# A change to a kernel

A Trainium2 kernel in raw Bass for eight cores. Each change is traced through the code before it is run; then its result is given, and at the end why.

## The inputs

From the reference program:

~~~python
D_MODEL = 1024
BATCH = 4
SEQ = 4096
DEPTH = 1
CHUNK = 64
N_META = 16
Q_BLOCK = 128
D_CONV = 512
CONV_WIDTH = 31
N_HEADS = 8
QK_NOPE = 64
QK_ROPE = 32
V_HEAD = 64
D_ATTN = N_HEADS * V_HEAD
Q_LORA = 384
KV_LORA = 256
ROPE_THETA = 10000.0
D_MIX = D_CONV + D_ATTN
D_IN = 2 * D_CONV + Q_LORA + KV_LORA + QK_ROPE
D_FF = 2816
FFN_CONV_WIDTH = 3
EPS = 1e-6
NEG = -1e30
def setup_inputs(seed: int = 0) -> dict:
    key = jax.random.key(seed)
    ks = jax.random.split(key, 24)
    f32 = jnp.float32
    def nrm(k, shape, scale):
        return jax.random.normal(k, shape, f32) * scale
    def gain(k, shape):
        return 1.0 + 0.02 * jax.random.normal(k, shape, f32)
    L = DEPTH
    return {
        'x': jax.random.normal(ks[0], (BATCH, SEQ, D_MODEL), f32),
        'meta_tokens': nrm(ks[1], (N_META, D_MODEL), 1.0),
        'mix_norm_g': gain(ks[2], (L, D_MODEL)),
        'w_in': nrm(ks[3], (L, D_MODEL, D_IN), D_MODEL ** -0.5),
        'q_norm_g': gain(ks[4], (L, Q_LORA)),
        'w_uq': nrm(ks[5], (L, Q_LORA, N_HEADS * (QK_NOPE + QK_ROPE)), Q_LORA ** -0.5),
        'kv_norm_g': gain(ks[6], (L, KV_LORA)),
        'w_ukv': nrm(ks[7], (L, KV_LORA, N_HEADS * (QK_NOPE + V_HEAD)), KV_LORA ** -0.5),
        'conv_w': nrm(ks[8], (L, CONV_WIDTH, D_CONV), CONV_WIDTH ** -0.5),
        'conv_b': nrm(ks[9], (L, D_CONV), 0.02),
        'conv_ln_g': gain(ks[10], (L, D_CONV)),
        'conv_ln_b': nrm(ks[11], (L, D_CONV), 0.02),
        'conv_out_g': gain(ks[12], (L, D_CONV)),
        'attn_out_g': gain(ks[13], (L, D_ATTN)),
        'w_out': nrm(ks[14], (L, D_MIX, D_MODEL), D_MIX ** -0.5),
        'ffn_norm_g': gain(ks[15], (L, D_MODEL)),
        'w_ffn_up': nrm(ks[16], (L, D_MODEL, 2 * D_FF), D_MODEL ** -0.5),
        'ffn_conv_w': nrm(ks[17], (L, FFN_CONV_WIDTH, 2 * D_FF), FFN_CONV_WIDTH ** -0.5),
        'ffn_conv_b': nrm(ks[18], (L, 2 * D_FF), 0.02),
        'w_ffn_down': nrm(ks[19], (L, D_FF, D_MODEL), D_FF ** -0.5),
        'final_norm_g': gain(ks[20], (D_MODEL,)),
    }
~~~

## The kernel

This version passes the check below. Parts that the changes do not touch are left out, as marked.

~~~python
import numpy as np
import ml_dtypes
from contextlib import ExitStack
import concourse.bass as bass
import concourse.mybir as mybir
from concourse.bass_utils import run_bass_kernel_spmd
F32 = mybir.dt.float32
BF = mybir.dt.bfloat16
AF = mybir.ActivationFunctionType
ALU = mybir.AluOpType
D = 1024
NWIN = 2080
HALO = 32
# ... lines 14 to 19 stand in the diff
SCALE = 96 ** -0.5
NEGM = -30000.0
UPAD = 30
V_GOUT = 0
V_CW = 8
V_CB = V_CW + 124
V_LG = V_CB + 4
V_LB = V_LG + 4
# ... lines 28 to 34 stand in the diff
        self.lo = lo
        self.hi = hi
        self.n = 0
# ... lines 38 to 43 left out
    def up(self, name, shape, dt=F32):
        sz = self._size(shape, dt)
        off = self.lo
        self.lo += sz
        assert self.lo <= self.hi, ("SBUF overflow", name, self.lo, self.hi)
        self.n += 1
        return self.nc.alloc_sbuf_tensor_at("%s_%d" % (name, self.n), list(shape), dt, offset=off)
# ... lines 51 to 56 left out
def blocks_of(n, bs=128):
    return [(r, min(bs, n - r)) for r in range(0, n, bs)]
def build():
    nc = bass.Bass("TRN2", target_bir_lowering=False)
    es = ExitStack()
    def dram(name, shape, dt=F32, out=False):
        return nc.dram_tensor(name, list(shape), dt, kind="ExternalOutput" if out else "ExternalInput")
    xw_d = dram("xw", [NWIN, D])
# ... lines 65 to 70 left out
    maskq_d = dram("maskq", [9, NWIN], BF)
    ident_d = dram("ident", [128, 128], BF)
    vecs_d = dram("vecs", [128, NV])
    gin_d = dram("gin", [128, D])
    gq_d = dram("gq", [128, 384])
    gkv_d = dram("gkv", [128, 256])
    gffn_d = dram("gffn", [128, D])
    gfin_d = dram("gfin", [128, D])
    win_d = dram("win", [128, 8, 1696])
    wuq_d = dram("wuq", [128, 3, 768])
    wk_d = dram("wk", [128, 2, 512])
    wv_d = dram("wv", [128, 2, 512])
    wout_d = dram("wout", [128, 8, D])
# ... lines 84 to 101 stand in the diff
    ckvnT = A.up("ckvnT", [128, 2, NK], BF)
    krotT = A.up("krotT", [32, NK], BF)
    cqnT = A.up("cqnT", [128, 3, NWIN], BF)
# ... lines 105 to 107 left out
    mark_lat = A.lo
    diag = A.up("diag", [128, 4, 31, 128], BF)
    uT = A.up("uT", [128, 4, UPAD + NWIN], BF)
    mark1 = A.lo
    win = A.up("win", [128, 8, 1696], BF)
    gin = A.up("gin", [128, D])
# ... lines 114 to 118 left out
    junk = A.up("junk", [128, D], BF)
    junku = A.up("junku", [128, 384], BF)
    nbs = [A.up("nb%d" % i, [128, D], BF) for i in range(2)]
# ... lines 122 to 127 left out
    A.lo = mark1
    y_sb = A.up("y_sb", [128, 4, 512])
    ybf = A.up("ybf", [128, 4, 512], BF)
    ysq = A.up("ysq", [128, 4, 512], BF)
# ... lines 132 to 137 stand in the diff
    Vt = A.up("Vt", [128, 33, 8, 65], BF)
    KTs = [A.up("KT%d" % i, [128, NK], BF) for i in range(2)]
# ... lines 140 to 142 left out
    qbf = [A.up("qbf%d" % i, [128, 768], BF) for i in range(2)]
    csq3 = A.up("csq3", [128, 17, 128])
# ... lines 145 to 164 stand in the diff
    for g in range(4):
        for bi, (r0, nb) in enumerate(blocks_of(512)):
            B1.append((xp_d, g * 512 + r0, nb, r0, g, g * 512 + r0, None, g * 4 + bi, None))
    B1.append((meta_d, 0, NMETA, 0, 4, NPRE, None, 16, None))
    B1.append((xw_d, 0, HALO, 0, 5, None, 0, None, 0))
    for g in range(4):
        for bi, (r0, nb) in enumerate(blocks_of(512)):
            B1.append((xw_d, HALO + g * 512 + r0, nb, r0, 6 + g, KOWN + g * 512 + r0, HALO + g * 512 + r0,
# ... lines 173 to 191 left out
    GL = []
# ... lines 193 to 259 left out
        for (c0, n) in key_tiles:
# ... lines 261 to 285 left out
    for u, un in enumerate(U3):
# ... lines 287 to 293 left out
        if un[0] != "E":
            slot[u] = len(slot_user)
            slot_user.append(u)
# ... lines 297 to 302 left out
    s_ocp = sem("o_copied")
    s_orc = sem("o_reciprocal")
# ... lines 305 to 356 stand in the diff
        e.dma_start(gin[:], gin_d.ap()).then_inc(s_gains, 16)
        e.dma_start(gq[:], gq_d.ap()).then_inc(s_gains, 16)
# ... lines 359 to 361 left out
        for b, (src, row, nb, r0, g, kcol, wcol, ck, cq) in enumerate(B1):
            if b >= 3:
                e.wait_ge(s_nb, b - 2)
            e.dma_start(xts[b % 3][:nb], src.ap()[row:row + nb, :]).then_inc(s_x[b % 3], 16)
# ... lines 366 to 373 left out
        for n in range(16):
            if n >= 2:
                e.wait_ge(s_wout, n - 1)
            kc, hf = n // 2, n % 2
            e.dma_start(wstage[n % 2][:], wout_d.ap()[:, kc, hf * 512:(hf + 1) * 512]).then_inc(s_wst[n % 2], 16)
        for (s, v) in END3:
# ... lines 380 to 401 stand in the diff
            e.dma_start(wuq[:, kc, :], wuq_d.ap()[:, kc, :], max_dma_last_dim=8192).then_inc(s_w3, 16)
        for kc in range(2):
            e.dma_start(wk[:, kc, :], wk_d.ap()[:, kc, :], max_dma_last_dim=8192).then_inc(s_w3, 16)
            e.dma_start(wv[:, kc, :], wv_d.ap()[:, kc, :], max_dma_last_dim=8192).then_inc(s_w3, 16)
        for (s, v) in END1 + END2:
            e.wait_ge(s, v)
        e.memset(rden[:], 0.0).then_inc(s_mem3, 1)
# ... lines 409 to 429 stand in the diff
        for t in range(STEPS1):
            b = t - 7
            if 0 <= b < NB1:
                nb = B1[b][2]
                for n in units_of(b):
                    _, kind, k = U1[n]
# ... lines 436 to 439 left out
                    if kind == "kv":
                        e.transpose(psb[:, tb, 0:nb], latkv[k % 2][:nb, 0:128], ident[:nb, :nb])
                        e.transpose(psb[:, tb, 128:128 + nb], latkv[k % 2][:nb, 128:256], ident[:nb, :nb])
                        e.transpose(psb[0:32, tb, 256:256 + nb], krot_sb[k % 2][:nb, 0:32], ident[:nb, :nb]).then_inc(s_pltr, 1)
                    else:
                        e.transpose(psb[:, tb, 0:nb], latq[k % 2][:nb, 0:128], ident[:nb, :nb])
                        e.transpose(psb[:, tb, 128:128 + nb], latq[k % 2][:nb, 128:256], ident[:nb, :nb])
                        e.transpose(psb[:, tb, 256:256 + nb], latq[k % 2][:nb, 256:384], ident[:nb, :nb]).then_inc(s_pltr, 1)
            if t in glu_at:
                m = glu_at[t]
                g, i, wcol, ntok, _ = GL[m]
# ... lines 451 to 456 left out
                for kc in range(8):
                    mm = e.matmul(ps[:, 7, 0:ntok], win[:, kc, 512 + i * 128:512 + (i + 1) * 128], nT[:, kc, 0:ntok], start=(kc == 0), stop=(kc == 7))
                mm.then_inc(s_pglu, 1)
            b = t - 5
            if 0 <= b < NB1:
                nb, r0, g = B1[b][2], B1[b][3], B1[b][4]
# ... lines 463 to 488 left out
        for ti, (c0, n) in enumerate(C2):
# ... lines 490 to 510 left out
        for bi, (c0, nk) in enumerate(key_blocks):
# ... lines 512 to 540 left out
    def pe_stage3b(e):
# ... lines 542 to 545 left out
        for t in range(len(U3) + 11):
# ... lines 547 to 555 left out
            if u in gidx:
                _, h, qc, nq, grp, first, last = U3[u]
# ... lines 558 to 563 left out
                for i, (kc0, nk, K, bi, qo) in enumerate(grp):
                    mm = e.matmul(ps[0:65, 6, qo:nq], Vt[:nk, bi, h, :], PTs[g % 2][:nk, i, qo:nq],
                                  start=(first and i == 0), stop=(last and i == len(grp) - 1))
                mm.then_inc(s_pv, 1)
            u = t
            if u in slot:
                r = slot[u]
                b0 = 2 * (r % 3)
# ... lines 572 to 577 left out
                if u in kidx:
                    _, h, c0, n = U3[u]
                    for kc in range(2):
                        mm = e.matmul(ps[0:64, b0, 0:n], wk[:, kc, h * 64:(h + 1) * 64], ckvnT[:, kc, c0:c0 + n], start=(kc == 0), stop=(kc == 1))
                    mm.then_inc(s_pk, 1)
                else:
                    _, h, qc, nq, grp, first, last = U3[u]
                    if first:
                        e.wait_ge(s_kcp, 9 * (h + 1))
# ... lines 587 to 669 stand in the diff
            b = t - 8
            if 0 <= b < NB1:
                nb, kcol, wcol = B1[b][2], B1[b][5], B1[b][6]
                for n in units_of(b):
                    tb = 2 + n % 2
                    e.wait_ge(s_pltr, n + 1)
                    if U1[n][1] == "kv":
                        src = psb[:, tb, 0:256].rearrange("p (k t) -> p k t", k=2)[:, :, 0:nb]
                        e.activation(ckvnT[:, :, kcol:kcol + nb], src, AF.Copy)
                        e.activation(krotT[0:32, kcol:kcol + nb], psb[0:32, tb, 256:256 + nb], AF.Copy).then_inc(s_latT, 1)
                    else:
                        src = psb[:, tb, 0:384].rearrange("p (k t) -> p k t", k=3)[:, :, 0:nb]
                        e.activation(cqnT[:, :, wcol:wcol + nb], src, AF.Copy).then_inc(s_latT, 1)
# ... lines 683 to 690 left out
            if 0 <= b < NB1:
                nb = B1[b][2]
                for n in units_of(b):
                    w = 256 if U1[n][1] == "kv" else 384
                    e.wait_ge(s_plat, n + 1)
                    e.activation(junku[:nb, 0:w], ps[:nb, 4 + n % 2, 0:w], AF.Square, accum_out=statu[:nb, 3 * n + 0:3 * n + 1]).then_inc(s_usq, 1)
                    e.wait_ge(s_usq, n + 1)
                    e.activation(statu[:nb, 3 * n + 1:3 * n + 2], statu[:nb, 3 * n + 0:3 * n + 1], AF.Sqrt, bias=EPS, scale=1.0 / w).then_inc(s_urt, 1)
            b = t - 4
            if 0 <= b < NB1:
                nb, r0, g = B1[b][2], B1[b][3], B1[b][4]
# ... lines 702 to 718 left out
    def act_stage2(e):
# ... lines 720 to 722 left out
        for ti, (c0, n) in enumerate(C2):
# ... lines 724 to 739 left out
            for i in range(4):
                k = ti * 4 + i
                e.wait_ge(s_t2, k + 1)
                e.activation(swT[:, i, c0:c0 + n], tmp2[k % 2][:, 0:n], AF.Silu, bias=vecs[:, V_LB + i:V_LB + i + 1],
                             scale=vecs[:, V_LG + i:V_LG + i + 1]).then_inc(s_sw, 1)
    def act_stage3a(e):
# ... lines 746 to 748 left out
        for bi, (c0, nk) in enumerate(key_blocks):
            e.wait_ge(s_pv0, bi + 1)
            src = ps[:nk, 6 + bi % 2, :].rearrange("p (h d) -> p h d", h=8)
            e.activation(Vt[:nk, bi, :, 0:64], src, AF.Copy).then_inc(s_v, 1)
        for t in range(17 + 3):
            bi = t - 3
            if bi >= 0:
                c0, nb = win_blocks[bi]
                e.wait_ge(s_pqt, bi + 1)
                src = psb[0:96, 4 + bi % 2, :].rearrange("p (h t) -> p h t", h=8)[:, :, 0:nb]
                e.activation(QT[0:96, :, c0:c0 + nb], src, AF.Copy).then_inc(s_qt, 1)
            bi = t - 1
            if 0 <= bi < 17:
                c0, nb = win_blocks[bi]
                for half in range(2):
                    e.wait_ge(s_pq, 2 * bi + half + 1)
                    if bi >= 2:
                        e.wait_ge(s_pqt, bi - 1)
                    src = ps[:nb, 2 * (bi % 2) + half, 0:384].rearrange("p (h d) -> p h d", h=4)
                    dst = qbf[bi % 2][:nb, half * 384:(half + 1) * 384].rearrange("p (h d) -> p h d", h=4)
                    e.activation(dst[:, :, 0:64], src[:, :, 0:64], AF.Copy).then_inc(s_qn, 1)
    def act_stage3b(e):
        for u, un in enumerate(U3):
            if un[0] != "G":
                continue
            _, h, qc, nq, grp, first, last = un
            g = gidx[u]
            gs, nk, qo = len(grp), grp[0][1], grp[0][4]
            b0 = 2 * (slot[u] % 3)
            e.wait_ge(s_qk, g + 1)
# ... lines 779 to 852 stand in the diff
        e.wait_ge(s_ident, 16)
        glu_at = {gl[4] + 1: m for m, gl in enumerate(GL)}
        for t in range(STEPS1):
            if t in glu_at:
                m = glu_at[t]
                g, i, wcol, ntok, _ = GL[m]
                e.wait_ge(s_sig, m + 1)
                e.tensor_tensor(uT[:, i, UPAD + wcol:UPAD + wcol + ntok], ps[:, 6, 0:ntok], sig_sb[m % 2][:, 0:ntok], ALU.mult).then_inc(s_glu, 1)
            b = t - 6
            if 0 <= b < NB1:
                nb, ck, cq = B1[b][2], B1[b][7], B1[b][8]
                for n in units_of(b):
                    _, kind, k = U1[n]
                    bank = 4 + n % 2
                    e.wait_ge(s_urt, n + 1)
                    e.reciprocal(statu[:nb, 3 * n + 2:3 * n + 3], statu[:nb, 3 * n + 1:3 * n + 2]).then_inc(s_urc, 1)
                    e.wait_ge(s_urc, n + 1)
                    if kind == "kv":
# ... lines 871 to 877 left out
                        e.tensor_tensor(rtmp[:nb, 0, :], x1, cos, ALU.mult).then_inc(s_rope, 1)
                        e.tensor_tensor(rtmp[:nb, 1, :], x2, sin, ALU.mult).then_inc(s_rope, 1)
                        e.wait_ge(s_rope, 6 * k + 2)
                        e.tensor_tensor(kr[:nb, 0:16], rtmp[:nb, 0, :], rtmp[:nb, 1, :], ALU.subtract).then_inc(s_rope, 1)
                        e.tensor_tensor(rtmp[:nb, 2, :], x2, cos, ALU.mult).then_inc(s_rope, 1)
                        e.tensor_tensor(rtmp[:nb, 3, :], x1, sin, ALU.mult).then_inc(s_rope, 1)
                        e.wait_ge(s_rope, 6 * k + 5)
                        e.tensor_tensor(kr[:nb, 16:32], rtmp[:nb, 2, :], rtmp[:nb, 3, :], ALU.add).then_inc(s_rope, 1)
# ... lines 886 to 909 left out
        for ti, (c0, n) in enumerate(C2):
# ... lines 911 to 933 left out
    def dve_stage3a(e):
# ... lines 935 to 941 left out
        for bi in range(17):
            c0, nb = win_blocks[bi]
            for half in range(2):
# ... lines 945 to 960 left out
                e.tensor_tensor(dst[:, :, 80:96], t[2], t[3], ALU.add).then_inc(s_qr, 1)
    def dve_stage3b(e):
        for t in range(len(U3) + 11):
            u = t - 10
            if u in eidx:
                _, h, qc, nq = U3[u]
# ... lines 967 to 969 left out
                e.tensor_tensor(oT[po:po + 64, h // 2, qc:qc + nq], osbs[n % 2][0:64, 0:nq], ps[0:64, 7, 0:nq], ALU.mult).then_inc(s_omul, 1)
            u = t - 5
            if u in eidx:
                _, h, qc, nq = U3[u]
# ... lines 974 to 979 left out
                e.reciprocal(rden[64:65, 0:nq], osbs[n % 2][64:65, 0:nq]).then_inc(s_orc, 1)
            u = t - 4
            if u in eidx:
                _, h, qc, nq = U3[u]
                n = eidx[u]
                e.wait_ge(s_pv, sum(1 for x in gidx if x < u))
# ... lines 986 to 989 left out
            if u in kidx:
                _, h, c0, n = U3[u]
                e.wait_ge(s_pk, kidx[u] + 1)
# ... lines 993 to 1083 stand in the diff
        block.tensor(pe_program)
        block.scalar(act_program)
        block.vector(dve_program)
# ... lines 1087 to 1090 left out
def _prep_shared(inp):
# ... lines 1092 to 1094 left out
    sh["ident"] = np.eye(128, dtype=np.float32).astype(ml_dtypes.bfloat16)
    vecs = np.zeros((128, NV), np.float32)
# ... lines 1097 to 1119 left out
    wup = f(inp["w_ffn_up"])[0].reshape(8, 128, 2, 22, 128)
# ... lines 1121 to 1191 left out
~~~

## The check

Each version is built for the chip and then run in the instruction-level simulator with its race detector on. The run must end, and the outputs must be finite and agree with the reference within bounds. A version can fail by a data race, a semaphore race, a deadlock, NaN or inf, wrong values, a read of memory that it has not written, or a refusal by the build. The simulator fills memory that was never written with NaN and refuses most reads of bytes that still belong to an earlier tile.

## Change 1, to the kernel above

~~~diff
--- before.py
+++ after.py
@@ -14,6 +14,8 @@
 NOWN = 2048
 NPRE = 2048
 NMETA = 16
+SEG = 512
+SEGW = SEG + 2
 NK = NPRE + NMETA + NOWN
 KOWN = NPRE + NMETA
 EPS = 1e-6
@@ -28,7 +30,6 @@
 V_FW = V_LB + 4
 V_FB = V_FW + 132
 NV = V_FB + 44
-FFN_MACROS = [[(32, 510), (542, 173)], [(715, 510), (1225, 173)], [(1398, 510), (1908, 172)]]
 class Arena:
     def __init__(self, nc, lo=16512, hi=229344):
         self.nc = nc
@@ -84,18 +85,21 @@
     wup_d = dram("wup", [22, 128, 8, 256])
     wdn_d = dram("wdn", [128, 22, D])
     out_d = dram("out", [NOWN, D], out=True)
+    h1_d = nc.dram_tensor("h1_spill", [NOWN, D], F32, kind="Internal")
     A = Arena(nc)
     ident = A.up("ident", [128, 128], BF)
     onesm = A.up("onesm", [128, 128], BF)
     onecol = A.up("onecol", [128, 1], BF)
     onesf = A.up("onesf", [128, 64], F32)
     vecs = A.up("vecs", [128, NV])
-    swT = A.up("swT", [128, 4, NWIN], BF)
     stat1 = A.up("stat1", [128, 34 * 3])
     statu = A.up("statu", [128, 50 * 3])
     statc = A.up("statc", [128, 18 * 6])
     statf = A.up("statf", [128, 18 * 3])
     statd = A.up("statd", [128, 18 * 3])
+    mhalf = A.up("mhalf", [128, 4])
+    mark_swT = A.lo
+    swT = A.up("swT", [128, 4, NWIN], BF)
     ps = es.enter_context(nc.psum_tensor("ps", [128, 8, 512], F32))
     psb = ps.bitcast(BF)
     mark_persist = A.lo
@@ -132,6 +136,7 @@
     stat = A.up("stat", [128, 3, 512])
     tmp2 = [A.up("tmp2_%d" % i, [128, 512]) for i in range(2)]
     A.lo = mark_lat
+    top_hi = A.hi
     wout = A.down("wout", [128, 8, D], BF)
     oT = A.down("oT", [128, 4, NWIN], BF)
     QT = A.up("QT", [128, 8, NWIN], BF)
@@ -145,20 +150,29 @@
     rt3 = A.up("rt3", [128, 4, 4, 16])
     wstage = [A.up("wst%d" % i, [128, 512]) for i in range(2)]
     A.lo = mark_persist
+    A.hi = top_hi
     gfin = A.up("gfin", [128, D])
+    nT2 = A.up("nT2", [128, 8, 4, SEGW], BF)
+    wups = [A.up("wup%d" % i, [128, 8, 256], BF) for i in range(4)]
+    mark_act = A.lo
+    actT = A.up("actT", [128, 22, 4, SEG], BF)
+    wdn = A.up("wdn", [128, 22, D], BF)
+    A.lo = mark_act
     gffn = A.up("gffn", [128, D])
-    wdn = A.up("wdn", [128, 22, D], BF)
-    h1 = A.up("h1", [128, 6, D])
-    nT2 = A.up("nT2", [128, 8, 688], BF)
-    actT = A.up("actT", [128, 22, 688], BF)
-    wups = [A.up("wup%d" % i, [128, 8, 256], BF) for i in range(2)]
-    xt5 = [A.up("xt5_%d" % i, [128, D]) for i in range(2)]
+    xt5 = [A.up("xt5_%d" % i, [128, D]) for i in range(3)]
+    h1s = [A.up("h1_%d" % i, [128, D]) for i in range(3)]
     sqs = [A.up("sq5_%d" % i, [128, 4, 128], BF) for i in range(2)]
     junk5 = A.up("junk5", [128, D], BF)
-    n2t = A.up("n2", [128, D], BF)
-    accs = [A.up("acc%d" % i, [128, 512]) for i in range(4)]
-    sgs = [A.up("sg%d" % i, [128, 512]) for i in range(2)]
-    outs = A.up("outs", [128, D])
+    n2s = [A.up("n2_%d" % i, [128, D], BF) for i in range(2)]
+    A.lo = mark_swT
+    accs = [[A.up("acc%d_%d" % (i, z), [128, SEG]) for z in range(2)] for i in range(3)]
+    sgs = [A.up("sg%d" % i, [128, SEG]) for i in range(2)]
+    A.lo = nT2_lo = mark_persist + 4096
+    h1r = [A.up("h1r%d" % i, [128, D]) for i in range(3)]
+    outs = [A.up("outs%d" % i, [128, D]) for i in range(2)]
+    junk6 = A.up("junk6", [128, D], BF)
+    exa = [A.up("exa%d" % z, [128, 22, 4, 2]) for z in range(2)]
+    ext = A.up("ext", [128, 22, 4, 2])
     def sem(name):
         return es.enter_context(nc.semaphore(name))
     B1 = []
@@ -305,52 +319,43 @@
     s_obc = sem("o_broadcast")
     s_omul = sem("o_scaled")
     END3 = [(s_omul, NE), (s_pv, NG), (s_exp, NG), (s_kcp, 72), (s_wout, 16), (s_qt, 17), (s_v, 33)]
-    BL, UP, DN = [], [], []
-    for mi, macro in enumerate(FFN_MACROS):
-        o = 0
-        hs = 0
-        bl, offs = [], []
-        for si, (s, n) in enumerate(macro):
-            offs.append(o)
-            for (r0, nb) in blocks_of(n + 2):
-                bl.append((mi, s, s - 2 + r0, nb, o + r0, hs))
-                hs += 1
-            o += n + 2
-        BL.append(bl)
-        UP.append([(j, si, offs[si], n) for j in range(22) for si, (s, n) in enumerate(macro)])
-    NBL = [len(bl) for bl in BL]
-    blo = [sum(NBL[:i]) for i in range(4)]
+    F1B = [(HALO - 2, 2)] + [(HALO + b * 128, 128) for b in range(16)]
+    NF1 = len(F1B)
+    UPU = [(j, k) for j in range(22) for k in range(4)]
     s_gains5 = sem("gains5_loaded")
-    s_actz = sem("actT_zeroed")
+    s_mhalf = sem("minus_half_set")
     s_sq5 = sem("mix_squared")
     s_pst = sem("mix_sums")
-    s_cst = sem("mix_sums_copied")
-    s_crt = sem("mix_root")
+    s_cst = sem("mix_means")
     s_crc = sem("mix_rstd")
-    s_x5 = [sem("x5_loaded%d" % i) for i in range(2)]
+    s_x5 = [sem("x5_loaded%d" % i) for i in range(3)]
     s_pmix = sem("mix_product")
     s_h = sem("h_steps")
     s_hsq = sem("h_squared")
-    s_hrt = sem("h_root")
+    s_hms = sem("h_mean")
     s_hrc = sem("h_rstd")
     s_n2 = sem("h_normed")
     s_pn2 = sem("n2_transposed")
     s_nT2 = sem("nT2_copied")
-    s_wup = [sem("wup_loaded%d" % i) for i in range(2)]
+    s_spill = sem("h_spilled")
+    s_wup = [sem("wup_loaded%d" % i) for i in range(4)]
     s_wdn = sem("wdn_loaded")
     s_pup = sem("up_product")
+    s_pux = sem("up_tail_product")
     s_acc = sem("up_biased")
     s_tap = sem("up_taps")
     s_sg = sem("up_silu")
     s_act = sem("up_gated")
+    s_ext = sem("up_tail_steps")
+    s_exs = sem("up_tail_silu")
+    s_h1r = [sem("h_reloaded%d" % i) for i in range(3)]
     s_pdn = sem("down_product")
     s_dadd = sem("down_added")
     s_dsq = sem("down_squared")
-    s_drt = sem("down_root")
+    s_dms = sem("down_mean")
     s_drc = sem("down_rstd")
     s_dout = sem("down_out")
     s_out = sem("out_stored")
-    NOUT = blo[3]
     def sp_program(e):
         e.dma_start(ident[:], ident_d.ap()).then_inc(s_ident, 16)
         e.dma_start(vecs[:], vecs_d.ap()).then_inc(s_vecs, 16)
@@ -380,22 +385,34 @@
             e.wait_ge(s, v)
         e.dma_start(gfin[:], gfin_d.ap()).then_inc(s_gains5, 16)
         e.dma_start(gffn[:], gffn_d.ap()).then_inc(s_gains5, 16)
-        for mi in range(3):
-            for k, (_, s, tok0, nb, col, hs) in enumerate(BL[mi]):
-                n = blo[mi] + k
-                if n >= 2:
-                    e.wait_ge(s_h, 4 * (n - 1))
-                e.dma_start(xt5[n % 2][:nb], xw_d.ap()[tok0:tok0 + nb, :]).then_inc(s_x5[n % 2], 16)
-            for k, (_, s, tok0, nb, col, hs) in enumerate(BL[mi]):
-                n = blo[mi] + k
-                lo = max(tok0, s)
+        for t in range(NF1 + 2):
+            if t < NF1:
+                tok0, nb = F1B[t]
+                if t >= 3:
+                    e.wait_ge(s_h, 4 * (t - 2))
+                e.dma_start(xt5[t % 3][:nb], xw_d.ap()[tok0:tok0 + nb, :]).then_inc(s_x5[t % 3], 16)
+            n = t - 2
+            if n >= 1:
+                e.wait_ge(s_h, 4 * (n + 1))
+                e.dma_start(h1_d.ap()[(n - 1) * 128:n * 128, :], h1s[n % 3][:]).then_inc(s_spill, 16)
+        e.wait_ge(s_pup, 88)
+        e.wait_ge(s_pux, 22)
+        e.wait_ge(s_spill, 16 * 16)
+        for t in range(16 + 2):
+            if t < 16:
+                if t >= 3:
+                    e.wait_ge(s_dout, t - 2)
+                e.dma_start(h1r[t % 3][:], h1_d.ap()[t * 128:(t + 1) * 128, :]).then_inc(s_h1r[t % 3], 16)
+            n = t - 2
+            if n >= 0:
                 e.wait_ge(s_dout, n + 1)
-                e.dma_start(out_d.ap()[lo - HALO:tok0 + nb - HALO, :], outs[lo - tok0:nb, :]).then_inc(s_out, 16)
-        e.wait_ge(s_out, 16 * NOUT)
+                e.dma_start(out_d.ap()[n * 128:(n + 1) * 128, :], outs[n % 2][:]).then_inc(s_out, 16)
+        e.wait_ge(s_out, 16 * 16)
     def pool_program(e):
         e.memset(onesm[:], 1.0 / 512.0).then_inc(s_mem, 1)
         e.memset(onecol[:], 1.0).then_inc(s_mem, 1)
         e.memset(onesf[:], 1.0).then_inc(s_mem, 1)
+        e.memset(mhalf[:], -0.5).then_inc(s_mhalf, 1)
         for kc in range(8):
             e.dma_start(win[:, kc, :], win_d.ap()[:, kc, :], max_dma_last_dim=8192).then_inc(s_win, 16)
         for kc in range(3):
@@ -409,21 +426,36 @@
         e.memset(Vt[:, :, :, 64:65], 1.0).then_inc(s_mem3, 1)
         for (s, v) in END3:
             e.wait_ge(s, v)
-        e.memset(actT[:], 0.0).then_inc(s_actz, 1)
-        for mi in range(3):
-            for k, (_, s, tok0, nb, col, hs) in enumerate(BL[mi]):
-                n = blo[mi] + k
-                if n >= 1:
-                    e.wait_ge(s_pst, 2 * n)
+        for j in range(4):
+            e.dma_start(wups[j][:], wup_d.ap()[j], max_dma_last_dim=8192).then_inc(s_wup[j], 16)
+        for t in range(NF1 + 4):
+            if t < NF1:
+                tok0, nb = F1B[t]
+                if t >= 1:
+                    e.wait_ge(s_pst, 2 * t)
                 e.tensor_tensor(sqs[0][:, :, 0:nb], swT[:, :, tok0:tok0 + nb], swT[:, :, tok0:tok0 + nb], ALU.mult).then_inc(s_sq5, 1)
                 e.tensor_tensor(sqs[1][:, :, 0:nb], oT[:, :, tok0:tok0 + nb], oT[:, :, tok0:tok0 + nb], ALU.mult).then_inc(s_sq5, 1)
-            for j in range(22):
-                w = mi * 22 + j
-                if w >= 2:
-                    e.wait_ge(s_pup, 2 * (w - 1))
-                e.dma_start(wups[w % 2][:], wup_d.ap()[j], max_dma_last_dim=8192).then_inc(s_wup[w % 2], 16)
-                if mi == 0:
-                    e.dma_start(wdn[:, j, :], wdn_d.ap()[:, j, :], max_dma_last_dim=8192).then_inc(s_wdn, 16)
+            n = t - 1
+            if 0 <= n < NF1:
+                nb = F1B[n][1]
+                e.wait_ge(s_cst, n + 1)
+                e.tensor_tensor(statc[:nb, 6 * n + 2:6 * n + 4], statc[:nb, 6 * n:6 * n + 2], mhalf[:nb, 0:2], ALU.pow).then_inc(s_crc, 1)
+            n = t - 3
+            if 0 <= n < NF1:
+                nb = F1B[n][1]
+                e.wait_ge(s_hms, n + 1)
+                e.tensor_tensor(statf[:nb, 3 * n + 2:3 * n + 3], statf[:nb, 3 * n + 1:3 * n + 2], mhalf[:nb, 0:1], ALU.pow).then_inc(s_hrc, 1)
+        for j in range(22):
+            if j >= 4:
+                e.wait_ge(s_pup, 4 * (j - 3))
+                e.wait_ge(s_pux, j - 3)
+                e.dma_start(wups[j % 4][:], wup_d.ap()[j], max_dma_last_dim=8192).then_inc(s_wup[j % 4], 16)
+            if j == 0:
+                e.wait_ge(s_pmix, NF1)
+            e.dma_start(wdn[:, j, :], wdn_d.ap()[:, j, :], max_dma_last_dim=8192).then_inc(s_wdn, 16)
+        for n in range(16):
+            e.wait_ge(s_dms, n + 1)
+            e.tensor_tensor(statd[:, 3 * n + 2:3 * n + 3], statd[:, 3 * n + 1:3 * n + 2], mhalf[:, 0:1], ALU.pow).then_inc(s_drc, 1)
     def pe_stage1(e):
         e.wait_ge(s_ident, 16)
         glu_at = {gl[4]: m for m, gl in enumerate(GL)}
@@ -587,83 +619,83 @@
                     for i, (kc0, nk, K, bi, qo) in enumerate(grp):
                         mm = e.matmul(ps[:nk, b0 + i, qo:nq], KTs[h % 2][0:K, kc0:kc0 + nk], QT[0:K, h, qc + qo:qc + nq], start=True, stop=True)
                     mm.then_inc(s_qk, 1)
-    def pe_stage5(e, mi):
-        bl = BL[mi]
-        n0 = blo[mi]
-        if mi == 0:
-            for (s, v) in END3:
-                e.wait_ge(s, v)
-        else:
-            e.wait_ge(s_tap, mi * 44 * 4)
-            e.wait_ge(s_dadd, 2 * n0)
-        for t in range(len(bl) + 6):
-            k = t - 6
-            if 0 <= k < len(bl):
-                n = n0 + k
-                nb = bl[k][3]
-                e.wait_ge(s_n2, n + 1)
-                if k >= 2:
-                    e.wait_ge(s_nT2, n - 1)
-                for kc in range(8):
-                    mm = e.transpose(psb[:, 4 + k % 2, kc * 128:kc * 128 + nb], n2t[:nb, kc * 128:(kc + 1) * 128], ident[:nb, :nb])
-                mm.then_inc(s_pn2, 1)
-            k = t - 3
-            if 0 <= k < len(bl):
-                n = n0 + k
-                _, s, tok0, nb, col, hs = bl[k]
-                if k >= 1:
-                    e.wait_ge(s_h, 4 * n)
-                for half in range(2):
-                    for i in range(4):
-                        e.matmul(ps[:nb, half, :], swT[:, i, tok0:tok0 + nb], wout[:, i, half * 512:(half + 1) * 512], start=(i == 0), stop=(i == 3))
-                    for i in range(4):
-                        mm = e.matmul(ps[:nb, 2 + half, :], oT[:, i, tok0:tok0 + nb], wout[:, 4 + i, half * 512:(half + 1) * 512], start=(i == 0), stop=(i == 3))
-                mm.then_inc(s_pmix, 1)
-            k = t - 1
-            if 0 <= k < len(bl):
-                n = n0 + k
-                nb = bl[k][3]
+    def pe_mix(e):
+        for (s, v) in END3:
+            e.wait_ge(s, v)
+        for t in range(NF1 + 4):
+            n = t - 1
+            if 0 <= n < NF1:
+                nb = F1B[n][1]
                 for z in range(2):
                     e.wait_ge(s_sq5, 2 * n + z + 1)
-                    if k >= 1:
-                        e.wait_ge(s_cst, 2 * (n - 1) + z + 1)
+                    if n >= 1:
+                        e.wait_ge(s_cst, n)
                     for i in range(4):
-                        mm = e.matmul(ps[:nb, 6 + z, 0:1], sqs[z][:, i, 0:nb], onecol[:, 0:1], start=(i == 0), stop=(i == 3))
+                        mm = e.matmul(ps[:nb, 7, z:z + 1], sqs[z][:, i, 0:nb], onecol[:, 0:1], start=(i == 0), stop=(i == 3))
                     mm.then_inc(s_pst, 1)
-        e.wait_ge(s_nT2, n0 + len(bl))
-        for k, (j, si, c0, n) in enumerate(UP[mi]):
-            uq = mi * 44 + k
-            w = mi * 22 + j
-            if si == 0:
-                e.wait_ge(s_wup[w % 2], 16 * (w // 2 + 1))
-            if k >= 3:
-                e.wait_ge(s_tap, 4 * (uq - 2))
-            b0 = 2 * (k % 3)
+            n = t - 2
+            if 0 <= n < NF1:
+                tok0, nb = F1B[n]
+                for half in range(2):
+                    u = 2 * n + half
+                    b0 = 2 * (u % 3)
+                    if u >= 3:
+                        e.wait_ge(s_h, 2 * (u - 2))
+                    for i in range(4):
+                        e.matmul(ps[:nb, b0, :], swT[:, i, tok0:tok0 + nb], wout[:, i, half * 512:(half + 1) * 512], start=(i == 0), stop=(i == 3))
+                    for i in range(4):
+                        mm = e.matmul(ps[:nb, b0 + 1, :], oT[:, i, tok0:tok0 + nb], wout[:, 4 + i, half * 512:(half + 1) * 512], start=(i == 0), stop=(i == 3))
+                    mm.then_inc(s_pmix, 1)
+            n = t - 4
+            if 0 <= n < NF1:
+                nb = F1B[n][1]
+                e.wait_ge(s_n2, n + 1)
+                if n >= 1:
+                    e.wait_ge(s_nT2, n)
+                for kc in range(8):
+                    mm = e.transpose(psb[:, 6, kc * 128:kc * 128 + nb], n2s[n % 2][:nb, kc * 128:(kc + 1) * 128], ident[:nb, :nb])
+                mm.then_inc(s_pn2, 1)
+    def pe_up(e):
+        e.wait_ge(s_nT2, NF1)
+        e.wait_ge(s_h, 4 * NF1)
+        for m, (j, k) in enumerate(UPU):
+            if k == 0:
+                e.wait_ge(s_wup[j % 4], 16 * (j // 4 + 1))
+            if m >= 3:
+                e.wait_ge(s_tap, 4 * (m - 2))
+            b0 = 2 * (m % 3)
             for z in range(2):
                 for kc in range(8):
-                    mm = e.matmul(ps[:, b0 + z, 0:n + 2], wups[w % 2][:, kc, z * 128:(z + 1) * 128], nT2[:, kc, c0:c0 + n + 2], start=(kc == 0), stop=(kc == 7))
+                    mm = e.matmul(ps[:, b0 + z, :], wups[j % 4][:, kc, z * 128:(z + 1) * 128], nT2[:, kc, k, 0:SEG], start=(kc == 0), stop=(kc == 7))
             mm.then_inc(s_pup, 1)
-        e.wait_ge(s_act, (mi + 1) * 44)
-        if mi == 0:
-            e.wait_ge(s_wdn, 16 * 22)
-        for k, (_, s, tok0, nb, col, hs) in enumerate(bl):
-            n = n0 + k
-            if k == 0:
-                e.wait_ge(s_tap, (mi + 1) * 44 * 4)
-            if k >= 2:
-                e.wait_ge(s_dadd, 2 * (n - 1))
-            b0 = 4 + 2 * (k % 2)
+            if k == 3:
+                for z in range(2):
+                    for kc in range(8):
+                        mm = e.matmul(ps[:, 6 + z, j * 16:(j + 1) * 16], wups[j % 4][:, kc, z * 128:(z + 1) * 128], nT2[:, kc, :, SEG - 2:SEG + 2],
+                                      start=(j == 0 and kc == 0), stop=(kc == 7), skip_group_check=True)
+                mm.then_inc(s_pux, 1)
+    def pe_down(e):
+        e.wait_ge(s_act, 88)
+        e.wait_ge(s_ext, 13)
+        e.wait_ge(s_wdn, 16 * 22)
+        e.wait_ge(s_tap, 4 * 88)
+        for n in range(16):
+            b0 = 2 * (n % 4)
+            if n >= 4:
+                e.wait_ge(s_dadd, 2 * (n - 3))
+            k, r = n // 4, (n % 4) * 128
             for half in range(2):
                 for j in range(22):
-                    mm = e.matmul(ps[:nb, b0 + half, :], actT[:, j, col:col + nb], wdn[:, j, half * 512:(half + 1) * 512], start=(j == 0), stop=(j == 21))
+                    mm = e.matmul(ps[:, b0 + half, :], actT[:, j, k, r:r + 128], wdn[:, j, half * 512:(half + 1) * 512], start=(j == 0), stop=(j == 21))
             mm.then_inc(s_pdn, 1)
     def pe_program(e):
         pe_stage1(e)
         pe_stage2(e)
         pe_stage3a(e)
         pe_stage3b(e)
-        for mi in range(3):
-            pe_stage5(e, mi)
+        pe_mix(e)
+        pe_up(e)
+        pe_down(e)
     def act_stage1(e):
         glu_at = {gl[4] + 1: m for m, gl in enumerate(GL)}
         for t in range(STEPS1):
@@ -779,74 +811,64 @@
             if g >= 2:
                 e.wait_ge(s_pv, g - 1)
             e.activation(PTs[g % 2][:nk, 0:gs, qo:nq], ps[:nk, b0:b0 + gs, qo:nq], AF.Exp, scale=SCALE).then_inc(s_exp, 1)
-    def act_stage5(e, mi):
-        bl = BL[mi]
-        n0 = blo[mi]
-        if mi == 0:
-            for (s, v) in END3:
-                e.wait_ge(s, v)
-        for t in range(len(bl) + 7):
-            k = t - 7
-            if 0 <= k < len(bl):
-                n = n0 + k
-                nb, col = bl[k][3], bl[k][4]
+    def act_mix(e):
+        for (s, v) in END3:
+            e.wait_ge(s, v)
+        for t in range(NF1 + 4):
+            n = t - 4
+            if 0 <= n < NF1:
+                nb = F1B[n][1]
                 e.wait_ge(s_pn2, n + 1)
-                if mi >= 1:
-                    e.wait_ge(s_pup, mi * 44)
-                src = psb[:, 4 + k % 2, :].rearrange("p (k t) -> p k t", k=8)[:, :, 0:nb]
-                e.activation(nT2[:, :, col:col + nb], src, AF.Copy).then_inc(s_nT2, 1)
-            k = t - 5
-            if 0 <= k < len(bl):
-                n = n0 + k
-                nb, hs = bl[k][3], bl[k][5]
+                src = psb[:, 6, :].rearrange("p (k t) -> p k t", k=8)
+                if n == 0:
+                    e.activation(nT2[:, :, 0, 0:2], src[:, :, 0:2], AF.Copy).then_inc(s_nT2, 1)
+                else:
+                    k, r = (n - 1) // 4, ((n - 1) % 4) * 128
+                    if r == 384 and k < 3:
+                        e.activation(nT2[:, :, k + 1, 0:2], src[:, :, 126:128], AF.Copy)
+                    e.activation(nT2[:, :, k, 2 + r:2 + r + 128], src[:, :, 0:128], AF.Copy).then_inc(s_nT2, 1)
+            n = t - 2
+            if 0 <= n < NF1:
+                nb = F1B[n][1]
                 e.wait_ge(s_h, 4 * n + 4)
-                e.activation(junk5[:nb], h1[:nb, hs, :], AF.Square, accum_out=statf[:nb, 3 * n + 0:3 * n + 1]).then_inc(s_hsq, 1)
+                e.activation(junk5[:nb], h1s[n % 3][:nb], AF.Square, accum_out=statf[:nb, 3 * n:3 * n + 1]).then_inc(s_hsq, 1)
                 e.wait_ge(s_hsq, n + 1)
-                e.activation(statf[:nb, 3 * n + 1:3 * n + 2], statf[:nb, 3 * n + 0:3 * n + 1], AF.Sqrt, bias=EPS, scale=1.0 / D).then_inc(s_hrt, 1)
-            k = t - 2
-            if 0 <= k < len(bl):
-                n = n0 + k
-                nb = bl[k][3]
-                for z in range(2):
-                    e.wait_ge(s_pst, 2 * n + z + 1)
-                    e.activation(statc[:nb, 6 * n + 3 * z:6 * n + 3 * z + 1], ps[:nb, 6 + z, 0:1], AF.Copy).then_inc(s_cst, 1)
-                    e.wait_ge(s_cst, 2 * n + z + 1)
-                    e.activation(statc[:nb, 6 * n + 3 * z + 1:6 * n + 3 * z + 2], statc[:nb, 6 * n + 3 * z:6 * n + 3 * z + 1], AF.Sqrt, bias=EPS, scale=1.0 / 512).then_inc(s_crt, 1)
-        NU = len(UP[mi])
-        for t in range(NU + 2):
-            k = t - 2
-            if 0 <= k < NU:
-                uq = mi * 44 + k
-                j, si, c0, n = UP[mi][k]
-                e.wait_ge(s_tap, 4 * uq + 4)
-                if uq >= 2:
-                    e.wait_ge(s_act, uq - 1)
-                e.activation(sgs[uq % 2][:, 0:n], accs[2 * (uq % 2)][:, 0:n], AF.Silu).then_inc(s_sg, 1)
-            k = t
-            if k < NU:
-                uq = mi * 44 + k
-                j, si, c0, n = UP[mi][k]
-                e.wait_ge(s_pup, uq + 1)
-                if uq >= 2:
-                    e.wait_ge(s_act, uq - 1)
+                e.activation(statf[:nb, 3 * n + 1:3 * n + 2], statf[:nb, 3 * n:3 * n + 1], AF.Identity, bias=EPS, scale=1.0 / D).then_inc(s_hms, 1)
+    def act_up(e):
+        e.wait_ge(s_pmix, 2 * NF1)
+        for t in range(88 + 3):
+            m = t - 1
+            if 0 <= m < 88:
+                j, k = UPU[m]
+                e.wait_ge(s_pup, m + 1)
+                if m >= 3:
+                    e.wait_ge(s_act, m - 2)
                 for z in range(2):
                     cc = j + 22 * z
-                    e.activation(accs[2 * (uq % 2) + z][:, 0:n], ps[:, 2 * (k % 3) + z, 2:n + 2], AF.Identity,
+                    e.activation(accs[m % 3][z][:], ps[:, 2 * (m % 3) + z, :], AF.Identity,
                                  bias=vecs[:, V_FB + cc:V_FB + cc + 1], scale=vecs[:, V_FW + cc * 3 + 2:V_FW + cc * 3 + 3]).then_inc(s_acc, 1)
-        for k in range(len(bl)):
-            n = n0 + k
-            nb, hs = bl[k][3], bl[k][5]
+            m = t - 2
+            if 0 <= m < 88:
+                e.wait_ge(s_tap, 4 * m + 2)
+                if m >= 2:
+                    e.wait_ge(s_act, m - 1)
+                e.activation(sgs[m % 2][:, 0:SEG - 2], accs[m % 3][0][:, 2:SEG], AF.Silu).then_inc(s_sg, 1)
+        e.wait_ge(s_ext, 12)
+        e.activation(ext[:], exa[0][:], AF.Silu).then_inc(s_exs, 1)
+    def act_down(e):
+        for n in range(16):
             e.wait_ge(s_dadd, 2 * n + 2)
-            e.activation(junk5[:nb], h1[:nb, hs, :], AF.Square, accum_out=statd[:nb, 3 * n + 0:3 * n + 1]).then_inc(s_dsq, 1)
+            e.activation(junk6[:], h1r[n % 3][:], AF.Square, accum_out=statd[:, 3 * n:3 * n + 1]).then_inc(s_dsq, 1)
             e.wait_ge(s_dsq, n + 1)
-            e.activation(statd[:nb, 3 * n + 1:3 * n + 2], statd[:nb, 3 * n + 0:3 * n + 1], AF.Sqrt, bias=EPS, scale=1.0 / D).then_inc(s_drt, 1)
+            e.activation(statd[:, 3 * n + 1:3 * n + 2], statd[:, 3 * n:3 * n + 1], AF.Identity, bias=EPS, scale=1.0 / D).then_inc(s_dms, 1)
     def act_program(e):
         act_stage1(e)
         act_stage2(e)
         act_stage3a(e)
         act_stage3b(e)
-        for mi in range(3):
-            act_stage5(e, mi)
+        act_mix(e)
+        act_up(e)
+        act_down(e)
     def dve_stage1(e):
         e.memset(uT[:, :, 0:UPAD], 0.0).then_inc(s_upad, 1)
         e.wait_ge(s_vecs, 16)
@@ -993,91 +1015,103 @@
                 if h >= 2:
                     e.wait_ge(s_qk, last_group_of_head[h - 2] + 1)
                 e.tensor_copy(KTs[h % 2][0:64, c0:c0 + n], ps[0:64, 2 * (slot[u] % 3), 0:n]).then_inc(s_kcp, 1)
-    def dve_stage5(e, mi):
-        bl = BL[mi]
-        n0 = blo[mi]
-        if mi == 0:
-            for (s, v) in END3:
-                e.wait_ge(s, v)
-            e.wait_ge(s_gains5, 32)
-            e.wait_ge(s_actz, 1)
-        for t in range(len(bl) + 6):
-            k = t - 5
-            if 0 <= k < len(bl):
-                n = n0 + k
-                nb, hs = bl[k][3], bl[k][5]
-                e.wait_ge(s_hrt, n + 1)
-                e.reciprocal(statf[:nb, 3 * n + 2:3 * n + 3], statf[:nb, 3 * n + 1:3 * n + 2]).then_inc(s_hrc, 1)
+    def dve_mix(e):
+        for (s, v) in END3:
+            e.wait_ge(s, v)
+        e.wait_ge(s_gains5, 32)
+        e.wait_ge(s_mhalf, 1)
+        for t in range(NF1 + 4):
+            n = t - 1
+            if 0 <= n < NF1:
+                nb = F1B[n][1]
+                e.wait_ge(s_pst, 2 * n + 2)
+                e.tensor_scalar(statc[:nb, 6 * n:6 * n + 2], ps[:nb, 7, 0:2], 1.0 / 512, EPS, ALU.mult, ALU.add).then_inc(s_cst, 1)
+            n = t - 2
+            if 0 <= n < NF1:
+                nb = F1B[n][1]
+                e.wait_ge(s_crc, n + 1)
+                e.wait_ge(s_x5[n % 3], 16 * (n // 3 + 1))
+                if n >= 4:
+                    e.wait_ge(s_spill, 16 * (n - 3))
+                for half in range(2):
+                    u = 2 * n + half
+                    b0 = 2 * (u % 3)
+                    hv = h1s[n % 3][:nb, half * 512:(half + 1) * 512]
+                    e.wait_ge(s_pmix, u + 1)
+                    e.scalar_tensor_tensor(hv, ps[:nb, b0, :], statc[:nb, 6 * n + 2:6 * n + 3], xt5[n % 3][:nb, half * 512:(half + 1) * 512], ALU.mult, ALU.add).then_inc(s_h, 1)
+                    e.wait_ge(s_h, 2 * u + 1)
+                    e.scalar_tensor_tensor(hv, ps[:nb, b0 + 1, :], statc[:nb, 6 * n + 3:6 * n + 4], hv, ALU.mult, ALU.add).then_inc(s_h, 1)
+            n = t - 3
+            if 0 <= n < NF1:
+                nb = F1B[n][1]
                 e.wait_ge(s_hrc, n + 1)
-                if n >= 1:
-                    e.wait_ge(s_pn2, n)
-                e.scalar_tensor_tensor(n2t[:nb], h1[:nb, hs, :], statf[:nb, 3 * n + 2:3 * n + 3], gffn[:nb], ALU.mult, ALU.mult).then_inc(s_n2, 1)
-            k = t - 4
-            if 0 <= k < len(bl):
-                n = n0 + k
-                nb, hs = bl[k][3], bl[k][5]
-                for z in range(2):
-                    e.wait_ge(s_crt, 2 * n + z + 1)
-                    e.reciprocal(statc[:nb, 6 * n + 3 * z + 2:6 * n + 3 * z + 3], statc[:nb, 6 * n + 3 * z + 1:6 * n + 3 * z + 2]).then_inc(s_crc, 1)
-                e.wait_ge(s_crc, 2 * n + 2)
-                e.wait_ge(s_pmix, n + 1)
-                e.wait_ge(s_x5[n % 2], 16 * (n // 2 + 1))
-                if mi >= 1:
-                    e.wait_ge(s_dout, blo[mi - 1] + min(hs + 1, NBL[mi - 1]))
-                for half in range(2):
-                    hv = h1[:nb, hs, half * 512:(half + 1) * 512]
-                    e.scalar_tensor_tensor(hv, ps[:nb, half, :], statc[:nb, 6 * n + 2:6 * n + 3], xt5[n % 2][:nb, half * 512:(half + 1) * 512], ALU.mult, ALU.add).then_inc(s_h, 1)
-                    e.wait_ge(s_h, 4 * n + 2 * half + 1)
-                    e.scalar_tensor_tensor(hv, ps[:nb, 2 + half, :], statc[:nb, 6 * n + 5:6 * n + 6], hv, ALU.mult, ALU.add).then_inc(s_h, 1)
-        NU = len(UP[mi])
-        for t in range(NU + 2):
-            k = t - 2
-            if 0 <= k < NU:
-                uq = mi * 44 + k
-                j, si, c0, n = UP[mi][k]
-                e.wait_ge(s_sg, uq + 1)
-                if mi >= 1 and k == 0:
-                    e.wait_ge(s_pdn, n0)
-                e.tensor_tensor(actT[:, j, c0 + 2:c0 + 2 + n], sgs[uq % 2][:, 0:n], accs[2 * (uq % 2) + 1][:, 0:n], ALU.mult).then_inc(s_act, 1)
-            k = t - 1
-            if 0 <= k < NU:
-                uq = mi * 44 + k
-                j, si, c0, n = UP[mi][k]
+                if n >= 2:
+                    e.wait_ge(s_pn2, n - 1)
+                e.scalar_tensor_tensor(n2s[n % 2][:nb], h1s[n % 3][:nb], statf[:nb, 3 * n + 2:3 * n + 3], gffn[:nb], ALU.mult, ALU.mult).then_inc(s_n2, 1)
+    def dve_up(e):
+        for t in range(88 + 3):
+            m = t - 1
+            if 0 <= m < 88:
+                j, k = UPU[m]
                 for z in range(2):
                     cc = j + 22 * z
-                    ac = accs[2 * (uq % 2) + z][:, 0:n]
-                    bank = 2 * (k % 3) + z
-                    e.wait_ge(s_acc, 2 * uq + 2)
-                    e.scalar_tensor_tensor(ac, ps[:, bank, 1:n + 1], vecs[:, V_FW + cc * 3 + 1:V_FW + cc * 3 + 2], ac, ALU.mult, ALU.add).then_inc(s_tap, 1)
-                    e.wait_ge(s_tap, 4 * uq + 2 * z + 1)
-                    e.scalar_tensor_tensor(ac, ps[:, bank, 0:n], vecs[:, V_FW + cc * 3:V_FW + cc * 3 + 1], ac, ALU.mult, ALU.add).then_inc(s_tap, 1)
-        for t in range(len(bl) + 1):
-            k = t - 1
-            if k >= 0:
-                n = n0 + k
-                nb, hs = bl[k][3], bl[k][5]
-                e.wait_ge(s_drt, n + 1)
-                e.reciprocal(statd[:nb, 3 * n + 2:3 * n + 3], statd[:nb, 3 * n + 1:3 * n + 2]).then_inc(s_drc, 1)
+                    ac = accs[m % 3][z][:, 2:SEG]
+                    bank = 2 * (m % 3) + z
+                    e.wait_ge(s_acc, 2 * m + z + 1)
+                    e.scalar_tensor_tensor(ac, ps[:, bank, 1:SEG - 1], vecs[:, V_FW + cc * 3 + 1:V_FW + cc * 3 + 2], ac, ALU.mult, ALU.add).then_inc(s_tap, 1)
+                    e.wait_ge(s_tap, 4 * m + 2 * z + 1)
+                    e.scalar_tensor_tensor(ac, ps[:, bank, 0:SEG - 2], vecs[:, V_FW + cc * 3:V_FW + cc * 3 + 1], ac, ALU.mult, ALU.add).then_inc(s_tap, 1)
+            m = t - 2
+            if 0 <= m < 88:
+                j, k = UPU[m]
+                e.wait_ge(s_sg, m + 1)
+                e.wait_ge(s_tap, 4 * m + 4)
+                e.tensor_tensor(actT[:, j, k, 0:SEG - 2], sgs[m % 2][:, 0:SEG - 2], accs[m % 3][1][:, 2:SEG], ALU.mult).then_inc(s_act, 1)
+        e.wait_ge(s_pux, 22)
+        for z in range(2):
+            x = ps[:, 6 + z, 0:352].rearrange("p (j k c) -> p j k c", j=22, k=4)
+            ck = 6 * z
+            for tap in (2, 1, 0):
+                wv_ = vecs[:, V_FW + 66 * z:V_FW + 66 * (z + 1)].rearrange("p (j w) -> p j w", w=3)[:, :, tap:tap + 1]
+                wb = wv_.unsqueeze(3).broadcast_to([128, 22, 4, 2])
+                if tap == 2:
+                    e.tensor_tensor(exa[z][:], x[:, :, :, 2:4], wb, ALU.mult).then_inc(s_ext, 1)
+                else:
+                    if tap == 0:
+                        e.wait_ge(s_ext, ck + 3)
+                    e.tensor_tensor(ext[:], x[:, :, :, tap:tap + 2], wb, ALU.mult).then_inc(s_ext, 1)
+                    e.wait_ge(s_ext, ck + (2 if tap == 1 else 4))
+                    e.tensor_tensor(exa[z][:], exa[z][:], ext[:], ALU.add).then_inc(s_ext, 1)
+            e.wait_ge(s_ext, ck + 5)
+            fb = vecs[:, V_FB + 22 * z:V_FB + 22 * (z + 1)].unsqueeze(2).unsqueeze(3).broadcast_to([128, 22, 4, 2])
+            e.tensor_tensor(exa[z][:], exa[z][:], fb, ALU.add).then_inc(s_ext, 1)
+        e.wait_ge(s_ext, 12)
+        e.wait_ge(s_exs, 1)
+        e.tensor_tensor(actT[:, :, :, SEG - 2:SEG], ext[:], exa[1][:], ALU.mult).then_inc(s_ext, 1)
+    def dve_down(e):
+        for t in range(16 + 1):
+            n = t
+            if n < 16:
+                b0 = 2 * (n % 4)
+                e.wait_ge(s_pdn, n + 1)
+                e.wait_ge(s_h1r[n % 3], 16 * (n // 3 + 1))
+                for half in range(2):
+                    hv = h1r[n % 3][:, half * 512:(half + 1) * 512]
+                    e.tensor_tensor(hv, ps[:, b0 + half, :], hv, ALU.add).then_inc(s_dadd, 1)
+            n = t - 1
+            if n >= 0:
                 e.wait_ge(s_drc, n + 1)
-                if n >= 1:
-                    e.wait_ge(s_out, 16 * n)
-                e.scalar_tensor_tensor(outs[:nb], h1[:nb, hs, :], statd[:nb, 3 * n + 2:3 * n + 3], gfin[:nb], ALU.mult, ALU.mult).then_inc(s_dout, 1)
-            k = t
-            if k < len(bl):
-                n = n0 + k
-                nb, hs = bl[k][3], bl[k][5]
-                b0 = 4 + 2 * (k % 2)
-                e.wait_ge(s_pdn, n + 1)
-                for half in range(2):
-                    hv = h1[:nb, hs, half * 512:(half + 1) * 512]
-                    e.tensor_tensor(hv, ps[:nb, b0 + half, :], hv, ALU.add).then_inc(s_dadd, 1)
+                if n >= 2:
+                    e.wait_ge(s_out, 16 * (n - 1))
+                e.scalar_tensor_tensor(outs[n % 2][:], h1r[n % 3][:], statd[:, 3 * n + 2:3 * n + 3], gfin[:], ALU.mult, ALU.mult).then_inc(s_dout, 1)
     def dve_program(e):
         dve_stage1(e)
         dve_stage2(e)
         dve_stage3a(e)
         dve_stage3b(e)
-        for mi in range(3):
-            dve_stage5(e, mi)
+        dve_mix(e)
+        dve_up(e)
+        dve_down(e)
     with nc.Block() as block:
         block.sync(sp_program)
         block.gpsimd(pool_program)
~~~

### Trace

1. The diff, hunk by hunk.
- Constants: SEG=512 and SEGW=514 arrive; FFN_MACROS goes.
- DRAM gains `h1_spill`.
- Persistent area: `mhalf` is new, and `swT` moves to the end behind `mark_swT`.
- Arena: `top_hi` saves the limit and `A.hi = top_hi` restores it. nT2, four wups, actT and wdn are laid out; the mix buffers overlay actT, accs/sgs overlay swT, and h1r/outs/exa overlay nT2.
- Block lists and semaphores: F1B has 17 blocks, UPU has 88 units. s_spill, s_h1r, s_pux, s_ext, s_cst and s_hms are set up or recounted.
- SP: xt5 loads, spills, reloads, stores.
- Pool: squares, pow, wups and wdn loads.
- PE: mix on banks 0-5, 6, 7; up on 0-5 with tails on 6-7; down on 0-7.
- ACT and DVE follow.

2. Space, in bytes per partition. From 16512: ident 256, onesm 256, onecol about 32, onesf 256, vecs 320*4=1280, stat1 408, statu 600, statc 432, statf 216, statd 216, mhalf 16, swT 16640. With padding, mark_persist is about 37150. Then gfin 4096, nT2 32896, wups 16384 give mark_act near 90530. actT 90112 and wdn 45056 end near 225700, below 229344 by about 3600. The rounding rule of `_size` is left out, but padding of twelve small tensors cannot use that. accs 12288 + sgs 4096 = 16384 fits in swT's 16640. The nT2 overlay is 12288+8192+2048+2112=24640, under 32896.

3. Does wdn overwrite wout and oT too early? wout is at 212960, oT at 196320; wdn spans about 180640-225700, so they overlap. `e.wait_ge(s_pmix, NF1)` asks 17, while s_pmix ends at 34. However, Pool has already run its trip n=16, waiting `s_hms` 17. ACT raises that after s_h 68, and DVE reaches 68 only after s_pmix 34. All mix matmuls are over; the pow loop closes it.

4. accs over swT: ACT waits `s_pmix, 2 * NF1`. The Pool squares feed s_sq5, then the s_pst matmuls, which stand before the pmix ones for that block. Closed.

5. mhalf is written and read by Pool. Pool waits s_cst, raised by DVE after `e.wait_ge(s_mhalf, 1)`, so the memset is complete. statc slots 6n..6n+3 are written by DVE (means) and Pool (pow) with s_cst and s_crc between. The operands of pow are SBUF fp32, so GpSimd touches no PSUM.

6. PSUM in mix. Bank 7 holds columns 0 and 1; the second `start` clears bits, but the first sum is already complete and its data stays. DVE reads after s_pst 2n+2, and PE rewrites after s_cst n. Bank 6: transposes wait s_nT2 n. Pairs 0-5: u=3 waits s_h 2, u=33 waits 62. Fine.

7. Tails. `start=(j == 0 and kc == 0)` clears banks 6 and 7 once. For j=1, columns 16-31 have clear bits, so kc=0 overwrites and later kc add, as the Trainium skill's PSUM page describes for groups with disjoint columns. pe_up waits for s_nT2 17 and s_h 68, so the old readers of banks 6 and 7 are done.

8. Numbers of the convolution. nT2[k] column 0 is token -2 of the segment; columns 2..511 yield tokens 0..509, and columns 510..513 yield the last two. Tap 2 takes 2:4, tap 1 1:3, tap 0 0:2. Weight index 66z+3j+tap agrees with cc*3. s_ext: six per z, 12, then 13; the waits 2, 3, 4, 5 (and 8, 9, 10, 11) match. Silu waits 12, the product waits s_exs. Sound.

9. Spills. SP, for n=1..16: `e.wait_ge(s_h, 4 * (n + 1))`, then a DMA from h1s[n%3] with `.then_inc(s_spill, 16)`. SP never waits on s_spill between spills. DVE before block n≥4: `e.wait_ge(s_spill, 16 * (n - 3))`, to reuse h1s[n%3] read by spill n-3.
Trip n=4: DVE has finished block 3, so s_h=16. Spill 1 needed 8, spill 2 needed 12, spill 3 needed 16, so all three may be in flight. The wait is for 16. Can increments of spill 2 or 3 help meet it? The DMA page says a DMA's up to 16 engines finish independently, that completion is not FIFO per issuing engine, and that two DMAs in flight sharing one semaphore let the count pass early. Nothing on SP separates them: xt5 load t=6 waits s_h only. So, by this count alone, 16 could be reached by a mix of increments, and h1s[1] might be rewritten while spill 1 still reads it. Trip n=10 waits 112 when spills up to 9 can have been issued, and n=16 waits 208 when spills up to 15 can have been. The suspicion stands.

10. Last spills against actT. DVE's largest s_spill wait is 208, leaving spills 14-16 unwaited except by SP's `16 * 16`, which comes after s_pup 88. h1s lies at mark_act+16384..28672; actT has 4096 bytes per j, so j=4..6 lands there. DVE writes unit m=16 (j=4,k=0) after s_sg and s_tap, whose chain goes to s_pup, s_nT2, s_h, with no s_spill. A second fault: a data race, met later than step 9.

11. Output. `e.wait_ge(s_out, 16 * (n - 1))` at n=2 wants store 0 while store 1 may be in flight; the SP loop issues it after s_dout 2 alone. The same shared count as step 9. The h1r, wups and xt5 loads, by contrast, have a semaphore per slot. The reload of h1_d waits for all 256, which is a full count.

12. Waits elsewhere. Down: n=4 waits s_dadd 2 for banks 0-1; s_wdn 352 is the full count; s_act 88 and s_ext 13 cover actT. No cycle appears: SP's spill n needs s_h only, and DVE at block 4 needs spill 1, issued after s_h 8.

13. Weighing. The shared s_spill count is met first, at block 4 of the mix, on every schedule that has spills 1-3 unordered by any wait. The actT overlay over h1s comes later in the up phase, and s_out later still. The forecast is a semaphore race on s_spill, with a data race on h1s as the alternative report.

Verdict before the run: it fails with a semaphore race (chance of passing: 9 in 100).

### Result

The version failed with a data race.

~~~text
RaceCondition: Single-core race (core 0)
WRITE(actT_75_117) without proper synchronization with prior op READ(h1_0_81_123) that updates h_spilled to 240, but this WRITE only waited on h_spilled >= 208. The prior op is SDMA packets on HWDGE queue of SP (qSPDynamicHW) engines 0,1,2,3,4,5,6,7,8,9,10,11,12,13,14,15 (#103 on engine 0).
Prior Instruction I-347 :  SP DMACopy out=[dt.float32@h1_spill_set+1835008:[[1024, 128], [1, 1024]]] in=[dt.float32@h1_0_81_123_set:[[1024, 128], [1, 1024]]] queue=qSPDynamicHW mode=Copy oob_is_err=True cce_op=AluOpType.bypass single_packet=False ant_dge_precooked=True  update:S[h_spilled]+=16
Current Instruction I-15989 : DVE TensorTensor out=[dt.bfloat16@actT_75_117_set+8192:[[45056, 128], [1, 510]]] in=[dt.float32@sg0_95_137_set:[[512, 128], [1, 510]], dt.float32@acc1_1_92_134_set+2:[[512, 128], [1, 510]]] op=AluOpType.mult  update:S[up_gated]++1
~~~

## Trying a fix

Step 10 found it: `h1_spill_set+1835008` is row 1792, spill 15, raising `h_spilled` to 240; `actT` at element 8192 is j=4, k=0, over `h1_0`, behind 208. `dve_up` must wait for every spill. The shared counts of steps 9 and 11 are mended per slot.

~~~diff
--- before.py
+++ after.py
@@ -338,5 +338,5 @@
     s_pn2 = sem("n2_transposed")
     s_nT2 = sem("nT2_copied")
-    s_spill = sem("h_spilled")
+    s_spill = [sem("h_spilled%d" % i) for i in range(3)]
     s_wup = [sem("wup_loaded%d" % i) for i in range(4)]
     s_wdn = sem("wdn_loaded")
@@ -356,5 +356,5 @@
     s_drc = sem("down_rstd")
     s_dout = sem("down_out")
-    s_out = sem("out_stored")
+    s_out = [sem("out_stored%d" % i) for i in range(2)]
     def sp_program(e):
         e.dma_start(ident[:], ident_d.ap()).then_inc(s_ident, 16)
@@ -395,8 +395,9 @@
             if n >= 1:
                 e.wait_ge(s_h, 4 * (n + 1))
-                e.dma_start(h1_d.ap()[(n - 1) * 128:n * 128, :], h1s[n % 3][:]).then_inc(s_spill, 16)
+                e.dma_start(h1_d.ap()[(n - 1) * 128:n * 128, :], h1s[n % 3][:]).then_inc(s_spill[n % 3], 16)
         e.wait_ge(s_pup, 88)
         e.wait_ge(s_pux, 22)
-        e.wait_ge(s_spill, 16 * 16)
+        for i, v in enumerate((5, 6, 5)):
+            e.wait_ge(s_spill[i], 16 * v)
         for t in range(16 + 2):
             if t < 16:
@@ -407,6 +408,7 @@
             if n >= 0:
                 e.wait_ge(s_dout, n + 1)
-                e.dma_start(out_d.ap()[n * 128:(n + 1) * 128, :], outs[n % 2][:]).then_inc(s_out, 16)
-        e.wait_ge(s_out, 16 * 16)
+                e.dma_start(out_d.ap()[n * 128:(n + 1) * 128, :], outs[n % 2][:]).then_inc(s_out[n % 2], 16)
+        for i in range(2):
+            e.wait_ge(s_out[i], 16 * 8)
     def pool_program(e):
         e.memset(onesm[:], 1.0 / 512.0).then_inc(s_mem, 1)
@@ -1033,5 +1035,5 @@
                 e.wait_ge(s_x5[n % 3], 16 * (n // 3 + 1))
                 if n >= 4:
-                    e.wait_ge(s_spill, 16 * (n - 3))
+                    e.wait_ge(s_spill[n % 3], 16 * ((n - 1) // 3))
                 for half in range(2):
                     u = 2 * n + half
@@ -1050,4 +1052,6 @@
                 e.scalar_tensor_tensor(n2s[n % 2][:nb], h1s[n % 3][:nb], statf[:nb, 3 * n + 2:3 * n + 3], gffn[:nb], ALU.mult, ALU.mult).then_inc(s_n2, 1)
     def dve_up(e):
+        for i, v in enumerate((5, 6, 5)):
+            e.wait_ge(s_spill[i], 16 * v)
         for t in range(88 + 3):
             m = t - 1
@@ -1103,5 +1107,5 @@
                 e.wait_ge(s_drc, n + 1)
                 if n >= 2:
-                    e.wait_ge(s_out, 16 * (n - 1))
+                    e.wait_ge(s_out[n % 2], 16 * (n // 2))
                 e.scalar_tensor_tensor(outs[n % 2][:], h1r[n % 3][:], statd[:, 3 * n + 2:3 * n + 3], gfin[:], ALU.mult, ALU.mult).then_inc(s_dout, 1)
     def dve_program(e):
~~~

Slots 0, 1 and 2 take 5, 6 and 5 spills, 16 in all, and `dve_up` waits for them before any `actT` write. Spill 16 needs only `s_h` 68, reached in `dve_mix`, so no cycle arises. Each slot has one DMA in flight. Three more semaphores are allocated. The tail arithmetic and the down phase lie after the reported write and may hide another fault; their counts agree in the code. Chance of passing: 83 in 100.

The patched version passed the check.

The run confirms that the patched version has no reported race and computes right values; it was not run on a chip. The patch cures the fault. The wait at the head of `dve_up` holds also the taps and the first 16 units, though only `actT` writes from unit 16 on meet h1s, so it is placed earlier than the reported pair needs. No run tested the per-slot hunks alone. Pool's `e.wait_ge(s_pmix, NF1)` could ask for `2 * NF1`, though the pow loop covers it.

## Why change 1 failed

The rule is the message's, and the Trainium skill's DMA page agrees: only the full completion count shows that a DMA has ended. Before the change h1 stayed in SBUF with space of its own, and no DMA read it while a later phase wrote `actT`. A chip has the same unordered pair and could spill wrong h1; how often is not run.

The trace in hindsight. Step 13 went wrong: "The shared s_spill count is met first, at block 4 of the mix". The run got past that place and reported no semaphore race there; ahead of that wait DVE waits for the full count of xt5 load n, which SP issues on the same queue after spill n-3.

Step 10 had the reported pair, but step 13 ranked it second. The printed code showed the difference: no wait ahead of the `actT` writes covers spills 14-16, while ahead of step 9's waits DVE has waited for xt5 load n, issued after spill n-3.

Step 9's overwrite of h1s does not stand as a hazard on a chip either, by the DMA page: up to three spills share one semaphore, but on each engine's queue a later descriptor that completes shows that the earlier one has finished reading, and load n follows spill n-3 on the same engines. Step 11's s_out is the same case up to n=14; at n=15 no h1r load follows store 13, so stores 13 and 14 can fill the shared count between them. The patched version has neither shared count: `s_spill[n % 3]` and `s_out[n % 2]` keep at most one DMA per semaphore in flight.

To carry over. When a buffer read by an outgoing DMA is overlaid by a later phase, check that the new write is ordered after the last DMAs' full count, by its own wait or through a chain of waits, not only after the count that reused the ring slot. In a forecast of this check, rank such an uncovered access above a shared DMA count where the engine has first waited for the full count of a later DMA on the same queue and engines.
